# Reordering of the first feed-forward front: row scaling, gate and form fills, and the T-form subtractions on the Scalar and Vector engines

A Trainium2 kernel in raw Bass, reviewed for correctness before it was run.

## The reference

~~~python
import jax, jax.numpy as jnp
from jax import lax
import numpy as np
D_MODEL = 1024
BATCH = 1
SEQ = 1024
DEPTH = 1
D_FF = 2816
GLA_HEADS = 4
GLA_DK = D_MODEL // 2
GLA_DV = D_MODEL
GLA_HK = GLA_DK // GLA_HEADS
GLA_HV = GLA_DV // GLA_HEADS
GLA_GATE_RANK = 16
GLA_GATE_NORMALIZER = 16.0
GLA_CHUNK = 64
CONV_DIM = D_MODEL
CONV_WIDTH = 31
SPLIT_SIZES = (GLA_DK, GLA_DK, GLA_DV, GLA_GATE_RANK, GLA_DV, 2 * CONV_DIM, 2 * D_MODEL)
SPLIT_POINTS = tuple(int(s) for s in np.cumsum(SPLIT_SIZES)[:-1])
MIX_IN_WIDTH = int(sum(SPLIT_SIZES))
EPS = 1e-6
kernel_name = "hybrid_gla_conformer_conv_macaron"
def rms_norm(x, g):
    x32 = x.astype(jnp.float32)
    y = x32 * lax.rsqrt(jnp.mean(x32 * x32, axis=-1, keepdims=True) + EPS)
    return y.astype(x.dtype) * g
def layer_norm(x, g, b):
    x32 = x.astype(jnp.float32)
    mu = jnp.mean(x32, axis=-1, keepdims=True)
    var = jnp.mean(jnp.square(x32 - mu), axis=-1, keepdims=True)
    return ((x32 - mu) * lax.rsqrt(var + EPS)).astype(x.dtype) * g + b
def swiglu_ffn(h, w_in, w_out):
    gate, up = jnp.split(h @ w_in, 2, axis=-1)
    return (jax.nn.silu(gate) * up) @ w_out
def gla_chunked(q, k, v, log_a):
    B, S, H, HK = q.shape
    HV = v.shape[-1]
    n = S // GLA_CHUNK
    def to_chunks(t):
        return t.reshape(B, n, GLA_CHUNK, H, t.shape[-1]).transpose(1, 0, 3, 2, 4)
    qc, kc, vc = to_chunks(q), to_chunks(k), to_chunks(v)
    bc = jnp.cumsum(to_chunks(log_a), axis=-2)
    causal = jnp.tril(jnp.ones((GLA_CHUNK, GLA_CHUNK), dtype=bool))[:, :, None]
    def step(state, inp):
        q_, k_, v_, b_ = inp
        diff = b_[..., :, None, :] - b_[..., None, :, :]
        decay = jnp.exp(jnp.where(causal, diff, -jnp.inf))
        attn = jnp.einsum('bhik,bhjk,bhijk->bhij', q_, k_, decay)
        o = jnp.einsum('bhij,bhjv->bhiv', attn, v_) + jnp.einsum('bhik,bhkv->bhiv', q_ * jnp.exp(b_), state)
        b_last = b_[..., -1:, :]
        k_dec = k_ * jnp.exp(b_last - b_)
        state = jnp.exp(b_last[..., 0, :])[..., None] * state + jnp.einsum('bhjk,bhjv->bhkv', k_dec, v_)
        return state, o
    state0 = jnp.zeros((B, H, HK, HV), jnp.float32)
    _, o = lax.scan(step, state0, (qc, kc, vc, bc))
    return o.transpose(1, 0, 3, 2, 4).reshape(B, S, H, HV)
def causal_depthwise_conv(u, w, b):
    y = lax.conv_general_dilated(
        u, w[:, None, :].astype(u.dtype), window_strides=(1,), padding=((CONV_WIDTH - 1, 0),),
        dimension_numbers=('NWC', 'WIO', 'NWC'), feature_group_count=u.shape[-1])
    return y + b
def token_mixer(h, w_mix_in, gla_w_gate_up, gla_b_gate, gla_norm_g, gla_w_proj,
                conv_dw_w, conv_dw_b, conv_ln_g, conv_ln_b, conv_w_proj, w_mix_out):
    B, S, _ = h.shape
    z = h @ w_mix_in
    q, k, v, g_lr, og, cu, gates = jnp.split(z, SPLIT_POINTS, axis=-1)
    q = q.reshape(B, S, GLA_HEADS, GLA_HK).astype(jnp.float32) * (GLA_HK ** -0.5)
    k = k.reshape(B, S, GLA_HEADS, GLA_HK).astype(jnp.float32)
    v = v.reshape(B, S, GLA_HEADS, GLA_HV).astype(jnp.float32)
    gate_logit = (g_lr @ gla_w_gate_up + gla_b_gate).astype(jnp.float32)
    log_a = (jax.nn.log_sigmoid(gate_logit) / GLA_GATE_NORMALIZER).reshape(B, S, GLA_HEADS, GLA_HK)
    o = gla_chunked(q, k, v, log_a)
    o = rms_norm(o, gla_norm_g.astype(jnp.float32)).reshape(B, S, GLA_DV).astype(h.dtype)
    y_gla = (o * jax.nn.silu(og)) @ gla_w_proj
    ua, ub = jnp.split(cu, 2, axis=-1)
    u = ua * jax.nn.sigmoid(ub)
    u = causal_depthwise_conv(u, conv_dw_w, conv_dw_b)
    u = jax.nn.silu(layer_norm(u, conv_ln_g, conv_ln_b))
    y_conv = u @ conv_w_proj
    gate_a, gate_b = jnp.split(jax.nn.sigmoid(gates), 2, axis=-1)
    return (gate_a * y_gla + gate_b * y_conv) @ w_mix_out
def setup_inputs(seed: int = 0) -> dict:
    key = jax.random.key(seed)
    ks = jax.random.split(key, 24)
    f32 = jnp.float32
    L = DEPTH
    def nrm(k, shape, scale):
        return jax.random.normal(k, shape, f32) * scale
    def gain(k, shape):
        return 1.0 + 0.05 * jax.random.normal(k, shape, f32)
    return {
        "x": jax.random.normal(ks[0], (BATCH, SEQ, D_MODEL), f32),
        "ffn1_pre_g": gain(ks[1], (L, D_MODEL)),
        "ffn1_w_in": nrm(ks[2], (L, D_MODEL, 2 * D_FF), D_MODEL ** -0.5),
        "ffn1_w_out": nrm(ks[3], (L, D_FF, D_MODEL), D_FF ** -0.5),
        "ffn1_post_g": gain(ks[4], (L, D_MODEL)),
        "mix_pre_g": gain(ks[5], (L, D_MODEL)),
        "w_mix_in": nrm(ks[6], (L, D_MODEL, MIX_IN_WIDTH), D_MODEL ** -0.5),
        "gla_w_gate_up": nrm(ks[7], (L, GLA_GATE_RANK, GLA_DK), GLA_GATE_RANK ** -0.5),
        "gla_b_gate": nrm(ks[8], (L, GLA_DK), 0.1),
        "gla_norm_g": gain(ks[9], (L, GLA_HV)),
        "gla_w_proj": nrm(ks[10], (L, GLA_DV, D_MODEL), GLA_DV ** -0.5),
        "conv_dw_w": nrm(ks[11], (L, CONV_WIDTH, CONV_DIM), CONV_WIDTH ** -0.5),
        "conv_dw_b": nrm(ks[12], (L, CONV_DIM), 0.02),
        "conv_ln_g": gain(ks[13], (L, CONV_DIM)),
        "conv_ln_b": nrm(ks[14], (L, CONV_DIM), 0.02),
        "conv_w_proj": nrm(ks[15], (L, CONV_DIM, D_MODEL), CONV_DIM ** -0.5),
        "w_mix_out": nrm(ks[16], (L, D_MODEL, D_MODEL), D_MODEL ** -0.5),
        "mix_post_g": gain(ks[17], (L, D_MODEL)),
        "ffn2_pre_g": gain(ks[18], (L, D_MODEL)),
        "ffn2_w_in": nrm(ks[19], (L, D_MODEL, 2 * D_FF), D_MODEL ** -0.5),
        "ffn2_w_out": nrm(ks[20], (L, D_FF, D_MODEL), D_FF ** -0.5),
        "ffn2_post_g": gain(ks[21], (L, D_MODEL)),
    }
def reference(x, ffn1_pre_g, ffn1_w_in, ffn1_w_out, ffn1_post_g,
              mix_pre_g, w_mix_in, gla_w_gate_up, gla_b_gate, gla_norm_g, gla_w_proj,
              conv_dw_w, conv_dw_b, conv_ln_g, conv_ln_b, conv_w_proj, w_mix_out, mix_post_g,
              ffn2_pre_g, ffn2_w_in, ffn2_w_out, ffn2_post_g):
    for l in range(DEPTH):
        f = swiglu_ffn(rms_norm(x, ffn1_pre_g[l]), ffn1_w_in[l], ffn1_w_out[l])
        x = x + 0.5 * rms_norm(f, ffn1_post_g[l])
        m = token_mixer(rms_norm(x, mix_pre_g[l]), w_mix_in[l], gla_w_gate_up[l], gla_b_gate[l],
                        gla_norm_g[l], gla_w_proj[l], conv_dw_w[l], conv_dw_b[l], conv_ln_g[l],
                        conv_ln_b[l], conv_w_proj[l], w_mix_out[l])
        x = x + rms_norm(m, mix_post_g[l])
        f = swiglu_ffn(rms_norm(x, ffn2_pre_g[l]), ffn2_w_in[l], ffn2_w_out[l])
        x = x + 0.5 * rms_norm(f, ffn2_post_g[l])
    return x
_drawn_inputs = setup_inputs
def setup_inputs(seed=0):
    import zlib
    import numpy as np
    out = dict(_drawn_inputs(seed))
    spreads = {}
    factors = {'conv_dw_b': 2.878, 'conv_ln_b': 5.617, 'ffn2_post_g': 3.473}
    for name, (base, spread) in spreads.items():
        noise = np.random.default_rng([zlib.crc32(name.encode()), seed]).standard_normal(out[name].shape)
        drawn = base * np.exp(spread * noise) if base else spread * noise
        out[name] = __import__('jax').numpy.asarray(drawn.astype(out[name].dtype))
    for name, factor in factors.items():
        out[name] = (out[name] * factor).astype(out[name].dtype)
    return out
~~~

## The kernel before

This version passed the check below.

Parts that the change does not touch are left out, as marked.

~~~python
import concourse.bass as bass
from concourse import mybir
from contextlib import ExitStack
D, SEQ, DFF = 1024, 1024, 2816
HEADS, DK, DV, RANK = 4, 128, 256, 16
TAPS = 31
EPS = 1e-6
P = 128
KT = D // P
TT = SEQ // P
HALF = SEQ // 2
FB = DFF // P
C_Q, C_K, C_V = 0, HEADS * DK, 2 * HEADS * DK
C_LR = C_V + HEADS * DV
C_OG = C_LR + RANK
C_UA = C_OG + D
C_UB = C_UA + D
C_GA = C_UB + D
C_GB = C_GA + D
V_FFN1, V_MIX, V_FFN2, V_CB, V_LG, V_LB, V_BG, V_GN = 0, 8, 16, 24, 32, 40, 48, 52
VROWS = 54
S_HEAD = 0
S_GP = S_HEAD + 8 * HEADS
S_CP = S_GP + 4
S_END = S_CP + 4
U_X = 0
U_HEAD = 0
U_GP = U_HEAD + 16 * HEADS
U_CP = U_GP + 8
U_END = U_CP + 8
G_N1A = 0
G_N1B = G_N1A + 4
G_HEAD = G_N1B + 4
G_LN = G_HEAD + 16 * HEADS
G_CP = G_LN + 4
H_LG, H_KT, H_LV, H_DIAG, H_ST, H_O, H_OT = 0, 1, 2, 9, 10, 12, 14
PRODUCTS = {"P1": ("A11", "B11", "X"), "P2": ("A12", "B21", "X"), "P3": ("S4", "B22", "W"), "P4": ("A22", "T4", "X"),
            "P5": ("S1", "T1", "Z"), "P6": ("S2", "T2", "Y"), "P7": ("S3", "T3", "Y")}
ORDER = ("P1", "P6", "P5", "P2", "P7", "P3", "P4")
SLOTS = [PRODUCTS[p][0] for p in ORDER]
SUMS = ("S1", "S3", "S2", "S4")
FILLS = ("B11", "B21", "B12", "B22", "T1", "T2", "T3", "T4")
FRONT_P = (["G00", "U00", "G01", "U01", "G10", "U10", "G11", "U11"],
           ["G00", "P1", "U00", "P2", "G01", "U01", "P5", "P6", "P3", "P7", "P4"])
FRONT_W0 = [("A11", "A11"), ("A12", "A12"), ("A21", "S3"), ("A22", "A22")]
FRONT_W = [("A11", 0, "A11", None), ("A12", 0, "A12", None), ("A11", 1, "S2", None), ("A21", 0, "S3", None),
           ("A22", 0, "A22", None), ("A12", 1, "S4", None), ("S1", 1, "S1", None), ("S2", 1, "S2", "P1"),
           ("S4", 1, "S4", "P2"), ("S3", 1, "S3", "U01"), ("A22", 1, "A22", "U01")]
TAKES = ("U2", "U4", "C11", "U3", "C22", "C12", "C21")
FRONT_T = ["C11", "U2", "U4", "C12", "U3", "C22", "C21"]
N_H, N_X = 2 * FB, 32
P_BASE = (0, 7 * FB - 6, 14 * FB - 9)
W_BASE = (0, 7 * FB - 10, 14 * FB - 13)
T_BASE = (0, 7 * FB - 14, 14 * FB - 21)
S_BASE = (0, 4 * FB - 8)
C_BASE = (0, FB - 2)
O_EXTRA = 16
NM = FB // 2
OUT_ORDER = ("P1", "P6", "P5", "P7", "P4", "P3", "P2")
N_L = len(OUT_ORDER) * NM
F_A22, F_A12, F_A11, F_S1, F_S2, F_S3, F_S4 = range(1, 8)
OUT_FORM = {"P1": F_A11, "P6": F_S2, "P5": F_S1, "P7": F_S3, "P4": F_A22, "P3": F_S4, "P2": F_A12}
OUT_RAW = {"P1": (0, 0), "P6": (1, 1), "P5": None, "P7": (1, 1), "P4": (1, 0), "P3": (1, 1), "P2": (1, 0)}
SUMMED = ("P1", "P6", "P7", "P4")
TAIL = {"P2": 4}
DRAINED = {"P1": 0, "P6": 4, "P5": 8, "P7": 12, "P4": 20, "P3": 24, "P2": 28}
N_TSUM, N_OUT, N_DRAIN = len(SUMMED) * NM, 4 * len(OUT_ORDER), 32
RAWS, SETS = 4, 4
N_FREED = sum(NM - TAIL.get(p, 1) for p in OUT_ORDER)
def products_done(n, j, name):
    if isinstance(j, int) and j < 2:
        return P_BASE[n] + FRONT_P[n].index(name) + 1
    return P_BASE[n] + 7 * j - (3 if n else 6) + ORDER.index(name) + 1
def taken_by(n, j, name):
    if isinstance(j, int) and j < 2:
        return T_BASE[n] + FRONT_T.index(name) + 1
    return T_BASE[n] + 7 * (j - 2 + n) + TAKES.index(name) + 1
def forms_done(n, j, name):
    if n == 0 and isinstance(j, int) and j == 2:
        return W_BASE[n] + 4 + FRONT_W2.index(name) + 1
    if isinstance(j, int) and j < 2:
        front = [f[:2] for f in FRONT_W].index((name, j)) if n else [f[0] for f in FRONT_W0].index(name)
        return W_BASE[n] + front + 1
    return W_BASE[n] + 7 * j - (3 if n else 10) + SLOTS.index(name) + 1
def fills_of(n, form):
    return N_X * n + 4 * (FILLS if n else XT_FILLS).index(form)
def out_step(l):
    return OUT_ORDER[l // NM], l % NM
def raw_landed(n, l):
    count = lambda x: 1 if OUT_RAW[out_step(x)[0]] is None else 2
    mine = [count(x) for x in range(N_L) if x % RAWS == l % RAWS]
    return 16 * (n * sum(mine) + sum(count(x) for x in range(l % RAWS, l + 1, RAWS)))
def summed(n, l):
    name, m = out_step(l)
    return N_TSUM * n + NM * SUMMED.index(name) + m + 1
def whole_steps(l):
    return sum(1 for x in range(l) if x % NM < NM - TAIL.get(OUT_ORDER[x // NM], 1))
CPLACE = [0, 1, 2, 5, 6, 7, 3, 4]
GP_KS = list(range(KT))
OT_EARLY = KT - 2
CT_KS = [7, 3, 0, 1, 2, 4, 5, 6]
OUT_KS = [0, 5, 1, 2, 3, 4, 6, 7]
POOL_TILES = (1, 3, 5)
def multiplied(q, t):
    tiles = [(a, b) for a in range(3) for b in POOL_TILES if b < 4 or a == 1]
    return tiles.index((q, t)) + 1
XT_FILLS = ("B11", "B21", "B12", "B22", "T2", "T1", "T3", "T4")
XT_SUMS = ("T1", "T3", "T2", "T4")
XT_PIECE = {"B12": 0, "T3": 0, "B21": 1, "T4": 1, "B11": 2, "T1": 2, "B22": 3, "T2": 3}
FRONT_W2 = ("S2", "S1", "A11", "A12", "S3", "S4", "A22")
XT_PARTS = (((0, 1), (1, 2), (2, 4), (4, 6), (6, 8)), ((0, 2), (2, 4), (4, 6), (6, 8)))
def xt_piece(half, k):
    return XT_PIECE[f"B{k // 4 + 1}{half + 1}"]
def xt_part(half, k):
    return next(i for i, (a, b) in enumerate(XT_PARTS[half]) if a <= k < b)
J_OG0, J_OG1, J_QK, J_V, J_CA, J_CB, J_G0, J_G1 = range(8)
def build(nc, x, ffn1_w_in, ffn1_w_out, ffn1_post_g, w_mix_in, gla_w_gate_up, gla_w_proj, conv_w_proj,
          w_mix_out, mix_post_g, ffn2_pre_g, ffn2_w_in, ffn2_w_out, ffn2_post_g, xt_c_in, cols_c, taps_c,
          ident_c, masks_c, out):
    F32, FR, U8 = mybir.dt.float32, mybir.dt.float32r, mybir.dt.uint8
    ACT, ALU = mybir.ActivationFunctionType, mybir.AluOpType
    ds = bass.ds
    ctx = ExitStack()
    def ktiles(w):
        return w[0, :, :].rearrange("(k p) n -> p k n", p=P)
    w1v, w2v, wmv = ktiles(ffn1_w_in), ktiles(ffn2_w_in), ktiles(w_mix_in)
    wgv, wcv = ktiles(gla_w_proj), ktiles(conv_w_proj)
    o1v, o2v, omv = ktiles(ffn1_w_out), ktiles(ffn2_w_out), ktiles(w_mix_out)
    xv = x[0, :, :].rearrange("(t p) n -> p t n", p=P)
    outv = out[0, :, :].rearrange("(t p) n -> p t n", p=P)
    def scratch(name, shape):
        return nc.dram_tensor(name, shape, F32, kind="Internal").ap()
    x1_d = scratch("x1_d", (P, TT, D))
    x2_d = scratch("x2_d", (P, TT, D))
    gate_d = scratch("gate_d", (2, KT, P, SEQ))
    ot_d = scratch("ot_d", (KT, P, SEQ))
    c_d = scratch("c_d", (KT, P, SEQ))
    m_d = scratch("m_d", (KT, P, SEQ))
    f_d = scratch("f_d", (NM, P, 8, HALF))
    with ctx:
        BASE = -(-nc.sbuf_base // 32) * 32
        def at(name, kb, shape, dt=F32):
            return nc.alloc_sbuf_tensor_at(name, shape, dt, offset=BASE + int(kb * 1024))
        XH = at("XH", 0, [P, KT, SEQ], FR)
        XL = at("XL", 32, [P, KT, SEQ], FR)
        w_raw = at("w_raw", 64, [P, 2, KT, 256])
        w_h = at("w_h", 80, [P, 2, KT, 256], FR)
        w_l = at("w_l", 96, [P, 2, KT, 256], FR)
        FACC = at("FACC", 112, [P, TT * D])
        HW = [at(f"HW{half}", kb, [P, KT, 2, HALF], FR) for half, kb in enumerate((112, 144))]
        XT = at("XT", 112, [P, 4, 4, HALF])
        XN = at("XN", 32, [P, 2, 4, HALF])
        E = at("E_front", 100, [P, 2, HALF])
        sq_x = at("sq_x", 160, [P, 4, HALF])
        s_x = at("s_x", 176, [P, 2, HALF])
        XN0 = at("XN0", 64, [P, 4, HALF])
        W0 = at("W0", 72, [P, 2, KT, P])
        diag_x = at("diag_x", 180, [P, 2, HALF])
        x_row = at("x_row", 168, [P, 2, HALF])
        o_raw = at("o_raw", 176, [P, 2, D])
        o_h = [at(f"o_h{k}", kb, [P, D], FR) for k, kb in enumerate((64, 0, 8, 16, 24, 72, 192.25, 200.25))]
        o_l = [at(f"o_l{k}", kb, [P, D], FR) for k, kb in enumerate((68, 4, 12, 20, 28, 76, 196.25, 108))]
# ... lines 163 to 169 left out
        XF = {f: (at(f"{f}h", kb, [P, 4, HALF], FR), at(f"{f}l", kb + 8, [P, 4, HALF], FR))
              for f, kb in {"B21": 0, "B22": 16, "T3": 32, "T1": 64, "B11": 144, "T2": 160, "T4": 176}.items()}
        XF["B12"] = (at("B12h", 176, [P, 4, HALF], FR), at("B12l", 184, [P, 4, HALF], FR))
        pw = at("pw", 48, [P, 2, 2, KT, P])
# ... lines 174 to 180 left out
        s_buf = at("s_buf", 112, [P, 4, HALF])
        T1 = at("T1_out", 0, [P, NM, HALF])
        T2 = at("T2_out", 22, [P, NM, HALF])
        B12 = at("B12_out", 64, [P, NM, HALF])
        f_raw = at("f_raw", 144, [P, RAWS, 2, HALF])
# ... lines 186 to 191 left out
        R = at("R", 128, [P, 3, SEQ])
        ON = at("ON", 128, [P, TT, DV])
# ... lines 194 to 205 left out
        CB = at("CB", 144, [P, KT, SEQ])
        OTF = [[at(f"OTF{half}{k}", kb, [P, HALF]) for k, kb in enumerate(kbs)] for half, kbs in enumerate((
# ... lines 208 to 221 left out
        PU = nc.alloc_psum_tensor("PU", [P, 2, 2, 512], F32)
        PG = nc.alloc_psum_tensor("PG", [P, 2, 1024], F32)
        GL, CACC = PG[:, 0, :], PG[:, 1, :]
        BANK = {"X": [PU[:, p, 0, :] for p in range(2)], "Y": [PU[:, p, 1, :] for p in range(2)],
                "Z": [PG[:, p, 0:512] for p in range(2)], "W": [PG[:, p, 512:1024] for p in range(2)]}
        TB = {f: [BANK["Z"][0], BANK["W"][0], BANK["X"][0], BANK["Y"][0]] if f in ("T3", "T4") else
              [BANK["Z"][0], BANK["W"][0], BANK["W"][1], BANK["Y"][1]] for f in FILLS}
        OUTB = [[PG[:, 0, 0:512], PG[:, 0, 512:1024]], [PG[:, 1, 0:512], PG[:, 1, 512:1024]],
                [PU[:, 0, 0, :], PU[:, 0, 1, :]], [PU[:, 1, 0, :], PU[:, 1, 1, :]]]
        XB = [PU[:, 0, 0, :], PU[:, 0, 1, :], PU[:, 1, 1, :], PU[:, 1, 0, :]]
        YB = [PG[:, 0, 0:512], PG[:, 0, 512:1024], PG[:, 1, 0:512], PG[:, 1, 512:1024]]
        MIXB = [OUTB[0], OUTB[1], OUTB[3], OUTB[2]]
# ... lines 234 to 238 left out
        def norm_place(form):
            places = {"B11": XN0[:, :, :], "B12": XN[:, 0, :, :], "B22": XN[:, 1, :, :]}
            return places[form] if form in places else XT[:, XT_PIECE[form], :, :]
        def sem(name):
            return ctx.enter_context(nc.semaphore(name))
# ... lines 244 to 265 left out
        xt_in = [[sem(f"xt_in{half}{i}") for i in range(len(c))] for half, c in enumerate(XT_PARTS)]
        w0_in, w0_ready, xsq, xsq_sum, x_var, x_eps, x_rstd, x_diag, x_rows, row_copied = [sem(n) for n in (
            "w0_in", "w0_ready", "xsq", "xsq_sum", "x_var", "x_eps", "x_rstd", "x_diag", "x_rows", "row_copied")]
        g_scaled, g_half, x_norm, x_t = sem("g_scaled"), sem("g_half"), sem("x_norm"), sem("x_t")
        x_full = [sem(f"x_full{b}") for b in range(3)]
        sq_half, half_eps, pre_half = sem("sq_half"), sem("half_eps"), sem("pre_half")
# ... lines 272 to 562 left out
        def _(pe):
# ... lines 564 to 701 left out
            def x_transposes(n, form):
                tile0 = {"B11": 0, "B21": 0, "B12": 4, "B22": 4, "T1": 0, "T2": 4, "T3": 4, "T4": 0}[form]
                f0 = {"B11": 0, "B21": 4, "B12": 0, "B22": 4, "T1": 0, "T2": 4, "T3": 0, "T4": 4}[form]
                ready = {"B11": (xn_ready, 12), "B12": (xn_ready, 16), "T1": (t12_sum, 4),
                         "T2": (t12_sum, 8), "T3": (t34_sum, 4), "T4": (t34_sum, 8)}
                if form in ("B11", "B21"):
                    pe.wait_ge(y_drained, 14 if form == "B11" else 16)
                if form in ready:
                    pe.wait_ge(*ready[form])
                for k in range(4):
                    r = fills_of(n, form) + k
                    if form == "T3" and k == 2:
                        pe.wait_ge(gated1, FB * n + 1)
                    elif form == "T3" and k == 3:
                        pe.wait_ge(hid_ready, N_H * n + 2)
                    elif form != "B11":
                        pe.wait_ge(x_lo, r - 3)
                    for j in range(4):
# ... lines 720 to 741 left out
            def x_spread(half):
                pe.wait_ge(x_diag, half + 1)
                pe.matmul(BANK["YW"[half]][1], ones_m[:, :], diag_x[:, half, :], start=True, stop=True).then_inc(x_rows, 1)
            def pair_block(up, half, bank):
                if up:
# ... lines 747 to 780 left out
            def hidden_phase(n):
                def front(name):
                    form, xform, _ = PRODUCTS[name]
                    slot = {f[:2]: f[2] for f in FRONT_W}[(form, 1)]
                    product(n, name, 1, 1, slot, fills_of(n, xform))
                x_transposes(n, "B11")
                x_transposes(n, "B21")
                whole(n, 0, 0)
                front("P1")
# ... lines 790 to 793 left out
                whole(n, 1, 0)
                x_transposes(n, "T1")
                whole(n, 1, 1)
                x_transposes(n, "T2")
                front("P5")
                x_transposes(n, "T3")
                front("P6")
                x_transposes(n, "T4")
                front("P3")
                front("P7")
# ... lines 804 to 1029 left out
        def _(act):
            A = act.activation
# ... lines 1032 to 1113 left out
            def x_fill(n, form, ks=range(4)):
                if form == "T4":
                    act.wait_ge(p_done, products_done(n, 0, "U01"))
                for k in ks:
# ... lines 1118 to 1133 left out
                A((sb1, u3)[half][:, 0, :], BANK["X"][0], ACT.Silu).then_inc((gated0, gated1)[half], 1)
            def hidden_pair(n, j, par, ahead, extra=None, copy=True):
                def following(name):
                    if ahead:
                        done = products_done(n, j, next(p for p in ORDER if PRODUCTS[p][0] == name))
                        form(n, name, ahead, 1 - par, None, done)
                    elif extra and name in extra:
                        extra[name]()
                if copy:
                    copy_p1(n, j, par)
                following("A11")
                following("S2")
                following("S1")
                following("A12")
                gate0(n, j, par)
                following("S3")
                following("S4")
                gate1(n, j, par)
                following("A22")
            def x_square(half, k):
                act.wait_ge(xt_in[half][xt_part(half, k)], 16)
                i = KT * half + k
                if i >= 4:
                    act.wait_ge(xsq_sum, 7 * ((i - 4) // KT) + max((i - 4) % KT, 1))
                A(sq_x[:, i % 4, :], XT[:, xt_piece(half, k), k % 4, :], ACT.Square).then_inc(xsq, 1)
            def xt_fill(form):
                src = norm_place(form)
                if form == "T4":
                    act.wait_ge(p_done, products_done(0, 1, "U11"))
                for k in range(4):
                    if form[0] == "B":
                        act.wait_ge(x_norm, fills_of(0, form) + k + 1)
                    elif k == 0:
                        act.wait_ge(x_t, XT_SUMS.index(form) + 1)
                    A(XF[form][0][:, k, :], src[:, k, :], ACT.Copy).then_inc(x_hi, 1)
            def copy_row(half):
                act.wait_ge(x_rows, half + 1)
                A(x_row[:, half, :], BANK["YW"[half]][1], ACT.Copy).then_inc(row_copied, 1)
            def raw_gate(half):
                act.wait_ge(g_scaled, half + 1)
                buf = (sb1, u3)[half][:, 0, :]
                A(buf, buf, ACT.Silu).then_inc((gated0, gated1)[half], 1)
            def pair_gate(half):
                act.wait_ge(p_done, products_done(0, 1, f"G1{half}"))
                A((sb1, u3)[half][:, 1, :], BANK["XZ"[half]][1], ACT.Silu).then_inc((gated0, gated1)[half], 1)
            def form0(i):
                name, slot = FRONT_W0[i]
                form(0, name, 1, 1, slot)
            def first_front():
                act.wait_ge(cols_in, 16)
                for half in range(2):
                    for k in range(KT):
                        x_square(half, k)
                copy_row(0)
                raw_gate(0)
                for i in range(4):
                    form0(i)
                xt_fill("B11")
                copy_row(1)
                xt_fill("B21")
                raw_gate(1)
                xt_fill("B12")
                xt_fill("B22")
                pair_gate(0)
                form(0, "S2", 2, 0)
                form(0, "S1", 2, 0)
                xt_fill("T2")
                form(0, "A11", 2, 0, None, products_done(0, 1, "G11"))
                pair_gate(1)
                xt_fill("T1")
                form(0, "A12", 2, 0, None, products_done(0, 1, "G11"))
                xt_fill("T3")
                form(0, "S3", 2, 0, None, products_done(0, 1, "U11"))
                copy_p1(0, 2, 0)
                act.wait_ge(s_part, 4)
                act.wait_ge(e_stored, 16)
                form(0, "S4", 2, 0)
                xt_fill("T4")
                form(0, "A22", 2, 0, None, products_done(0, 1, "U11"))
                act.wait_ge(o_stored, 32)
                hidden_pair(0, 2, 0, 3, None, False)
                hidden_pair(0, 3, 1, 4)
            def hidden_phase(n):
                if n:
                    form(n, "A11", 2, 0, None, products_done(n, 0, "G01"))
                    form(n, "S2", 2, 0, None, products_done(n, 1, "P6"))
                    form(n, "S1", 2, 0, None, products_done(n, 1, "P5"))
                    form(n, "A12", 2, 0, None, products_done(n, 0, "G01"))
                    form(n, "S3", 2, 0, None, products_done(n, 1, "P7"))
                    form(n, "S4", 2, 0, None, products_done(n, 1, "P3"))
                    gate1(n, 1, 1)
                    form(n, "A22", 2, 0, None, products_done(n, 1, "P4"))
                    act.wait_ge(s_part, 4 * NM * n + 4)
                else:
                    first_front()
                with act.Fori(1 if n else 2, FB // 2 - 1) as i:
                    hidden_pair(n, 2 * i, 0, (i, 2 * i + 1))
                    hidden_pair(n, 2 * i + 1, 1, (i + 1, 2 * i + 2))
                hidden_pair(n, FB - 2, 0, FB - 1)
                hidden_pair(n, FB - 1, 1, None, {"S3": lambda: step_hi(n, 0), "A22": lambda: step_hi(n, 1)})
            def set_free(n, l):
                name, m = out_step(l)
                if m < NM - TAIL.get(name, 1):
                    act.wait_ge(step_done, N_FREED * n + whole_steps(l + 1))
                else:
                    act.wait_ge(o_done, N_OUT * n + 4 * (l // NM) + 4)
            def step_hi(n, l):
                name, m = out_step(l)
                r, s = l % RAWS, l % SETS
                act.wait_ge(f_full[r], raw_landed(n, l))
                if name in ("P6", "P7", "P4"):
                    act.wait_ge(t_sum, summed(n, l))
                if l < 2:
                    act.wait_ge(p_done, products_done(n, FB - 1, "P6"))
                elif l < SETS:
                    act.wait_ge(p_done, P_BASE[n + 1])
                    if l == 3:
                        act.wait_ge(hid_ready, N_H * (n + 1))
                else:
                    set_free(n, l - SETS)
                if name in ("P6", "P5"):
                    if name == "P5":
                        act.wait_ge(t_sum, N_TSUM * n + m + 1)
                    A(f_h[s][:, 0, :], f_raw[:, r, 0, :], ACT.Copy)
                    A(f_h[s][:, 1, :], (T2 if name == "P6" else T1)[:, m, :], ACT.Copy).then_inc(f_hi, 1)
                else:
                    A(f_h[s][:, :, :], f_raw[:, r, :, :], ACT.Copy).then_inc(f_hi, 1)
            def out_phase(n, q):
                for l in range(2, N_L):
                    step_hi(n, l)
                    if 59 <= l < 63:
                        square1(l - 59, q, o_drained, N_DRAIN * n + DRAINED["P4"] + l - 58)
# ... lines 1266 to 1280 left out
            def front_rest(n):
# ... lines 1282 to 1288 left out
                whole_gate(n, 1)
                x_fill(n, "T1")
                front_forms(n, 9, 11)
                x_fill(n, "T2")
                x_fill(n, "T3")
                x_fill(n, "T4")
            hidden_phase(0)
            def s2(t):
# ... lines 1297 to 1505 left out
            s1(4), s2(4), s1(5), s2(5), s1(6)
            x_fill(1, "B11")
            s2(6), s1(7)
            x_fill(1, "B21")
            s2(7)
            front_rest(1)
# ... lines 1512 to 1516 left out
        def _(dve):
            TT_, STT, TS = dve.tensor_tensor, dve.scalar_tensor_tensor, dve.tensor_scalar
# ... lines 1519 to 1673 left out
            def hidden_phase(n):
                evens = hid[:, 0, 0, :], hid[:, 0, 1, :]
                if n:
                    take(n, 1, 1, "U2")
                    take(n, 1, 1, "U4")
                    x_rest(n, "T4")
                    sums(n, 2, 0, 1)
                    for name in ("C12", "U3", "C22", "C21"):
# ... lines 1682 to 1698 left out
            def step_sum(n, l):
# ... lines 1700 to 1704 left out
                if name == "P1":
                    dve.wait_ge(b12_full[m // 4], 16 * (n + 1))
                    dve.wait_ge(p_done, P_BASE[n + 1])
                    op = TT_(T1[:, m, :], B12[:, m, :], b, ALU.subtract)
                elif name == "P6":
                    dve.wait_ge(t_sum, N_TSUM * n + m + 1)
                    op = TT_(T2[:, m, :], b, T1[:, m, :], ALU.subtract)
                elif name == "P7":
                    op = TT_(b, b, B12[:, m, :], ALU.subtract)
                else:
                    dve.wait_ge(t_sum, N_TSUM * n + NM + m + 1)
                    op = TT_(b, b, T2[:, m, :], ALU.subtract)
                op.then_inc(t_sum, 1)
            def step_lo(n, l):
# ... lines 1719 to 1721 left out
                if name in ("P6", "P5"):
                    TT_(f_l[s][:, 0, :], f_raw[:, r, 0, :], f_h[s][:, 0, :], ALU.subtract)
                    TT_(f_l[s][:, 1, :], (T2 if name == "P6" else T1)[:, m, :], f_h[s][:, 1, :], ALU.subtract)\
                        .then_inc(f_lo, 1)
                else:
# ... lines 1727 to 1753 left out
                else:
                    op = TT_(c11, bank, c11, ALU.add)
                op.then_inc(o_drained, 1)
            def out_phase(n, q):
                step_sum(n, 0)
                step_lo(n, 2)
                step_sum(n, 1)
                step_sum(n, 2)
                for l in range(3, N_L):
                    if l < NM:
                        step_lo(n, l)
                        step_sum(n, l)
                        if 4 <= l < 8:
                            hidden_sums(n, NM - 1, (hid[:, 0, 0, :], hid[:, 0, 1, :]), (l - 4,))
                        if l == NM - 1:
                            step_sum(n, NM)
                    else:
                        if l + 1 < N_L:
                            step_sum(n, l + 1)
                        step_lo(n, l)
                    for name, at_l in (("P1", 13), ("P6", 24), ("P5", 35), ("P7", 46), ("P4", 57), ("P3", 68)):
                        if l == at_l:
                            for t in range(4):
                                drain(n, name, t)
                    if l in (61, 63, 65, 67):
                        post((l - 61) // 2, q)
                    if 71 <= l < 75:
                        gain_half(l - 67, q, 1)
            def w0_scale(i):
                up, k = ((0, slice(0, 4)), (0, slice(4, 8)), (1, slice(0, 8)))[i]
                w = W0[:, up, k, :]
                g = cols[:, V_FFN1 + k.start:V_FFN1 + k.stop].rearrange("p (k a) -> p k a", a=1)
                TT_(w, w, g.to_broadcast([P, k.stop - k.start, P]), ALU.mult).then_inc(w0_ready, 1)
            def xsq_add(half, k):
                dve.wait_ge(xsq, KT * half + k + 1)
                if k > 1:
                    dve.wait_ge(xsq_sum, 7 * half + k - 1)
                first = sq_x[:, (KT * half) % 4, :] if k == 1 else s_x[:, half, :]
                TT_(s_x[:, half, :], first, sq_x[:, (KT * half + k) % 4, :], ALU.add).then_inc(xsq_sum, 1)
            def x_eps_add(half):
                dve.wait_ge(x_var, half + 1)
                TS(st[:, 8 * half:8 * half + 4], BANK["YW"[half]][1][:, 0:4], EPS, None, ALU.add).then_inc(x_eps, 1)
            def x_diagonal(half):
                dve.wait_ge(x_rstd, half + 1)
                for c in range(4):
                    last = TS(diag_x[:, half, c * P:(c + 1) * P], ident[:, :], st[:, 8 * half + 4 + c:8 * half + 5 + c],
                              float(D), ALU.mult, ALU.mult)
                last.then_inc(x_diag, 1)
            def g_scale(half):
                dve.wait_ge(row_copied, half + 1)
                dve.wait_ge(p_done, products_done(0, 0, f"G0{half}"))
                TT_((sb1, u3)[half][:, 0, :], BANK["XZ"[half]][0], x_row[:, half, :], ALU.mult).then_inc(g_scaled, 1)
            def xt_norm(form):
                half, k0 = int(form[2]) - 1, 4 * (int(form[1]) - 1)
                if form == "B21":
                    dve.wait_ge(p_done, products_done(0, 0, "U00"))
                for k in range(4):
                    x = XT[:, XT_PIECE[form], k, :]
                    STT(norm_place(form)[:, k, :], x, cols[:, V_FFN1 + k0 + k:V_FFN1 + k0 + k + 1], BANK["YW"[half]][1], ALU.mult, ALU.mult)\
                        .then_inc(x_norm, 1)
            def xt_rest(form):
                src = norm_place(form)
                dve.wait_ge(x_hi, fills_of(0, form) + 4)
                hi, lo = XF[form]
                TT_(lo[:, :, :], src, hi[:, :, :], ALU.subtract).then_inc(x_lo, 4)
            def xt_sum(form):
                t1, t2, t3, t4 = (XT[:, XT_PIECE[f], :, :] for f in ("T1", "T2", "T3", "T4"))
                dst, a, b = {"T1": (t1, XN[:, 0, :, :], XN0[:, :, :]), "T3": (t3, XN[:, 1, :, :], XN[:, 0, :, :]),
                             "T2": (t2, XN[:, 1, :, :], t1), "T4": (t4, t4, t2)}[form]
                if form == "T1":
                    dve.wait_ge(x_norm, 16)
                elif form == "T3":
                    dve.wait_ge(p_done, products_done(0, 0, "U01"))
                elif form == "T2":
                    dve.wait_ge(x_t, 1)
                else:
                    dve.wait_ge(x_t, 3)
                TT_(dst, a, b, ALU.subtract).then_inc(x_t, 1)
            def form_rest(name):
                dve.wait_ge(form_hi, forms_done(0, 2, name))
                i = SLOTS.index(name)
                TT_(ws[:, i, 1, :, :], form_source(name, 0), ws[:, i, 0, :, :], ALU.subtract).then_inc(form_lo, 1)
            def raw_hidden(half):
                dve.wait_ge((gated0, gated1)[half], 1)
                buf = (sb1, u3)[half][:, 0, :]
                TT_(buf, BANK["YW"[half]][1], buf, ALU.mult).then_inc(g_half, 1)
                dve.wait_ge(g_half, half + 1)
                dve.wait_ge(p_done, products_done(0, 0, f"U0{half}"))
                TT_(E[:, half, :], BANK["YW"[half]][0], buf, ALU.mult).then_inc(hid_ready, 1)
            def pair_hidden(half):
                done_product(0, 1, f"U1{half}")
                dve.wait_ge((gated0, gated1)[half], 2)
                buf = (sb1, u3)[half][:, 1, :]
                TT_(buf, BANK["YW"[half]][1], buf, ALU.mult).then_inc(hid_ready, 1)
            def first_front():
                dve.wait_ge(cols_in, 16)
                dve.wait_ge(w0_in, 16)
                w0_scale(0)
                dve.wait_ge(gate_full[0], 16)
                w0_scale(1)
                for k in range(1, 6):
                    xsq_add(0, k)
                dve.wait_ge(up_full[0], 16)
                w0_scale(2)
                xsq_add(0, 6), xsq_add(0, 7)
                x_eps_add(0)
                for k in range(1, 4):
                    xsq_add(1, k)
                dve.wait_ge(ident_in, 16)
                x_diagonal(0)
                for k in range(4, 8):
                    xsq_add(1, k)
                g_scale(0)
                xt_norm("B11")
                x_eps_add(1)
                xt_norm("B21")
                x_diagonal(1)
                xt_rest("B11")
                xt_rest("B21")
                g_scale(1)
                raw_hidden(0)
                xt_norm("B12")
                xt_norm("B22")
                xt_rest("B12")
                xt_rest("B22")
                raw_hidden(1)
                xt_sum("T1")
                xt_sum("T3")
                xt_sum("T2")
                pair_hidden(0)
                xt_rest("T2")
                dve.wait_ge(form_lo, forms_done(0, 2, "S1"))
                form_rest("A11")
                xt_rest("T1")
                pair_hidden(1)
                form_rest("A12")
                xt_rest("T3")
                form_rest("S3")
                dve.wait_ge(x_lo, fills_of(0, "T1") + 4)
                take(0, 2, 0, "U2")
                dve.wait_ge(x_lo, fills_of(0, "T3") + 4)
                hidden_sums(0, 0, (E[:, 0, :], E[:, 1, :]), range(4), (sb1[:, 1, :], u3[:, 1, :]))
                take(0, 2, 0, "U4")
                form_rest("S4")
                xt_sum("T4")
                take(0, 2, 0, "C11")
                xt_rest("T4")
                form_rest("A22")
                dve.wait_ge(o_stored, 32)
                dve.wait_ge(e_stored, 16)
                sums(0, 3, 1, 1)
                hidden_pair(0, 2, 0, False, 3)
                sums(0, 4, 0, 2)
                hidden_pair(0, 3, 1)
                hidden_sums(0, 1, (hid[:, 0, 0, :], hid[:, 0, 1, :]))
            def front_rest(n):
                for t in range(4):
                    t1_sum(n, t)
                sums(n, 1, 1, 0)
                x_rest(n, "B12")
                x_rest(n, "B22")
                whole_hidden(n, 0)
                take(n, 1, 1, "C11")
                for t in range(4):
                    t2_sum(n, t)
                x_rest(n, "T1")
                whole_hidden(n, 1)
                x_rest(n, "T2")
                x_rest(n, "T3")
            hidden_phase(0)
            out_phase(0, 0)
            def n1_fill(half, fps):
                fill(lambda p, b: PG[:, p, b * 512:(b + 1) * 512], g_free, V_MIX, half, 0, fps)
            n1_fill(0, (0, 1))
            drain(0, "P2", 0), gain_half(4, 0, 0)
            drain(0, "P2", 1), post_halves(4, 0), gain_half(5, 0, 0)
            n1_fill(0, (2, 3))
            drain(0, "P2", 2), post_halves(5, 0), gain_half(6, 0, 0)
            drain(0, "P2", 3), post_halves(6, 0), gain_half(7, 0, 0), post_halves(7, 0)
            dve.wait_ge(const_set, 3)
            dve.wait_ge(taps_in, 16)
            dve.wait_ge(mask_in, 16)
            dve.memset(A_sb[:, :, :], 0.0).then_inc(gla_zero, 1)
            for a in range(2):
                dve.memset(ub[:, a, 0:TAPS - 1], 0.0).then_inc(conv_free, 1)
            n1_fill(1, range(4))
            dve.memset(S_sb[:, 0, :], 0.0).then_inc(gla_zero, 1)
            bc = b_sb[:, :].rearrange("p (c n) -> p c n", n=P)
            def taps(h, a, first, last):
                per = 2 * TAPS - 1
                for w in range(first, last):
                    tap = cw[:, ds(8 * w + a + 2 * h, 1)]
                    for half in range(2):
                        n = 2 * w + half
                        tok = slice(half * HALF, (half + 1) * HALF)
                        src = ub[:, a, half * HALF + w:half * HALF + w + HALF]
                        if w == 0:
                            dve.wait_ge(pool_mul, 8 * h + 6 + 2 * a)
                            op = TS(CACC[:, tok], src, tap, cols[:, ds(V_CB + a + 2 * h, 1)], ALU.mult, ALU.add)
# ... lines 1953 to 2162 left out
            mix_drain(1, 3)
            x_rest(1, "B11")
            pre(6)
            x_rest(1, "B21")
            post(7, 1)
            pre(7)
# ... lines 2169 to 2176 left out
        def _(pool):
            PT, PS = pool.tensor_tensor, pool.tensor_scalar
# ... lines 2179 to 2401 left out
INPUTS = ["x", "ffn1_w_in", "ffn1_w_out", "ffn1_post_g", "w_mix_in", "gla_w_gate_up", "gla_w_proj", "conv_w_proj",
          "w_mix_out", "mix_post_g", "ffn2_pre_g", "ffn2_w_in", "ffn2_w_out", "ffn2_post_g"]
COLUMNS = ((V_FFN1, "ffn1_pre_g"), (V_MIX, "mix_pre_g"), (V_FFN2, "ffn2_pre_g"), (V_CB, "conv_dw_b"),
           (V_LG, "conv_ln_g"), (V_LB, "conv_ln_b"), (V_BG, "gla_b_gate"), (V_GN, "gla_norm_g"))
def kernel(**inputs):
# ... lines 2407 to 2422 left out
    args = [nc.dram_tensor(n, a.shape, mybir.dt.from_np(a.dtype), kind="ExternalInput").ap() for n, a in arrays.items()]
    out = nc.dram_tensor("out_dram", (1, SEQ, D), mybir.dt.float32, kind="ExternalOutput").ap()
# ... lines 2425 to 2428 left out
~~~

## The change

The change shortens the start of the first feed-forward phase. The normalised B11 and B21 forms no longer queue behind the raw gate's scaling, so `xt_norm("B11")` starts on the broadcast row itself and the Scalar engine splits both forms before `raw_gate(0)`. T2 is computed before T3 because its fill is needed first. T4 is computed and filled earlier, so that the last product of the block does not wait for it.

~~~diff
--- before.py
+++ after.py
@@ -104,9 +104,9 @@
 def multiplied(q, t):
     tiles = [(a, b) for a in range(3) for b in POOL_TILES if b < 4 or a == 1]
     return tiles.index((q, t)) + 1
 XT_FILLS = ("B11", "B21", "B12", "B22", "T2", "T1", "T3", "T4")
-XT_SUMS = ("T1", "T3", "T2", "T4")
+XT_SUMS = ("T1", "T2", "T3", "T4")
 XT_PIECE = {"B12": 0, "T3": 0, "B21": 1, "T4": 1, "B11": 2, "T1": 2, "B22": 3, "T2": 3}
 FRONT_W2 = ("S2", "S1", "A11", "A12", "S3", "S4", "A22")
 XT_PARTS = (((0, 1), (1, 2), (2, 4), (4, 6), (6, 8)), ((0, 2), (2, 4), (4, 6), (6, 8)))
 def xt_piece(half, k):
@@ -1184,14 +1184,14 @@
                 for half in range(2):
                     for k in range(KT):
                         x_square(half, k)
                 copy_row(0)
-                raw_gate(0)
                 for i in range(4):
                     form0(i)
                 xt_fill("B11")
+                xt_fill("B21")
+                raw_gate(0)
                 copy_row(1)
-                xt_fill("B21")
                 raw_gate(1)
                 xt_fill("B12")
                 xt_fill("B22")
                 pair_gate(0)
@@ -1204,12 +1204,12 @@
                 form(0, "A12", 2, 0, None, products_done(0, 1, "G11"))
                 xt_fill("T3")
                 form(0, "S3", 2, 0, None, products_done(0, 1, "U11"))
                 copy_p1(0, 2, 0)
+                xt_fill("T4")
                 act.wait_ge(s_part, 4)
                 act.wait_ge(e_stored, 16)
                 form(0, "S4", 2, 0)
-                xt_fill("T4")
                 form(0, "A22", 2, 0, None, products_done(0, 1, "U11"))
                 act.wait_ge(o_stored, 32)
                 hidden_pair(0, 2, 0, 3, None, False)
                 hidden_pair(0, 3, 1, 4)
@@ -1804,9 +1804,11 @@
                 dve.wait_ge(p_done, products_done(0, 0, f"G0{half}"))
                 TT_((sb1, u3)[half][:, 0, :], BANK["XZ"[half]][0], x_row[:, half, :], ALU.mult).then_inc(g_scaled, 1)
             def xt_norm(form):
                 half, k0 = int(form[2]) - 1, 4 * (int(form[1]) - 1)
-                if form == "B21":
+                if form == "B11":
+                    dve.wait_ge(x_rows, 1)
+                elif form == "B21":
                     dve.wait_ge(p_done, products_done(0, 0, "U00"))
                 for k in range(4):
                     x = XT[:, XT_PIECE[form], k, :]
                     STT(norm_place(form)[:, k, :], x, cols[:, V_FFN1 + k0 + k:V_FFN1 + k0 + k + 1], BANK["YW"[half]][1], ALU.mult, ALU.mult)\
@@ -1821,14 +1823,13 @@
                 dst, a, b = {"T1": (t1, XN[:, 0, :, :], XN0[:, :, :]), "T3": (t3, XN[:, 1, :, :], XN[:, 0, :, :]),
                              "T2": (t2, XN[:, 1, :, :], t1), "T4": (t4, t4, t2)}[form]
                 if form == "T1":
                     dve.wait_ge(x_norm, 16)
-                elif form == "T3":
+                elif form == "T2":
                     dve.wait_ge(p_done, products_done(0, 0, "U01"))
-                elif form == "T2":
                     dve.wait_ge(x_t, 1)
-                else:
-                    dve.wait_ge(x_t, 3)
+                elif form == "T4":
+                    dve.wait_ge(x_t, 2)
                 TT_(dst, a, b, ALU.subtract).then_inc(x_t, 1)
             def form_rest(name):
                 dve.wait_ge(form_hi, forms_done(0, 2, name))
                 i = SLOTS.index(name)
@@ -1862,13 +1863,13 @@
                 dve.wait_ge(ident_in, 16)
                 x_diagonal(0)
                 for k in range(4, 8):
                     xsq_add(1, k)
-                g_scale(0)
                 xt_norm("B11")
                 x_eps_add(1)
                 xt_norm("B21")
                 x_diagonal(1)
+                g_scale(0)
                 xt_rest("B11")
                 xt_rest("B21")
                 g_scale(1)
                 raw_hidden(0)
@@ -1877,10 +1878,10 @@
                 xt_rest("B12")
                 xt_rest("B22")
                 raw_hidden(1)
                 xt_sum("T1")
+                xt_sum("T2")
                 xt_sum("T3")
-                xt_sum("T2")
                 pair_hidden(0)
                 xt_rest("T2")
                 dve.wait_ge(form_lo, forms_done(0, 2, "S1"))
                 form_rest("A11")
@@ -1890,13 +1891,13 @@
                 xt_rest("T3")
                 form_rest("S3")
                 dve.wait_ge(x_lo, fills_of(0, "T1") + 4)
                 take(0, 2, 0, "U2")
+                xt_sum("T4")
                 dve.wait_ge(x_lo, fills_of(0, "T3") + 4)
                 hidden_sums(0, 0, (E[:, 0, :], E[:, 1, :]), range(4), (sb1[:, 1, :], u3[:, 1, :]))
                 take(0, 2, 0, "U4")
                 form_rest("S4")
-                xt_sum("T4")
                 take(0, 2, 0, "C11")
                 xt_rest("T4")
                 form_rest("A22")
                 dve.wait_ge(o_stored, 32)
~~~

## The check

The check is the build for the chip, then a run in the instruction-level simulator with its race detector on. The run must end, and the outputs must be finite and agree with the reference within bounds. The ways it can end:

A. it passes
B. a data race: two accesses to the same memory (SBUF, PSUM or DRAM) that nothing orders, a PSUM bank conflict among them
C. a semaphore race: a wait that different increments can meet, or an increment or clear that is not ordered with a wait and can change what the wait sees
D. deadlock or hang: instructions wait on each other for ever, whether the build finds the cycle, the simulator stops, or the run times out
E. NaN or inf turns up in an output or on the way
F. wrong values: finite, but they differ from the reference by more than the check allows
G. a read of memory that was never written or still holds another tile's data, or an access out of bounds
H. the build refuses the kernel: no space, an operand or instruction that the hardware rules do not allow, or a check of the builder such as low-precision accumulation
I. the chip stops the program with an error

## The review, before the run

**T sums.** `XT_SUMS` becomes T1, T2, T3, T4.
- `xt_fill` waits `XT_SUMS.index(form) + 1`, giving T1 1, T2 2, T3 3, T4 4. This matches the new Vector order.
- T2 overwrites piece 3, the raw B22 that G01 and U01 read. The U01 wait moved with it.
- T3 overwrites piece 0 later on the same queue, so that wait covers it too.
- T2 reads T1 after `x_t >= 1`, and T4 reads T2 after `x_t >= 2`. Both counts are right.

**T3's form over XN.** T3 hi/lo at 32..48 KB covers `XN`, which T1, T2 and T3 read. The fill now waits for 3, so all three reads are over. Safe.

**T4 earlier.**
- It rewrites piece 1, the normalised B21. The Scalar read of B21 ended before `xt_rest("B21")` passed `x_hi` 8.
- The Vector read is covered by the `x_lo` wait for T1, which is 24.
- T4 hi at 176 KB shares bytes with B12. `xt_fill("T4")` waits for U11, the last pair block using B12.
- Pieces 1 and 3 already had to live until the later T4 sum, so U2, U4 and `hidden_sums` cannot use them.

**Deadlock around T4.** The Scalar engine needs `x_t` 4 before `form(0, "S4", 2, 0)`. The Vector engine reaches `xt_sum("T4")` after form S3 and take U2. U2 needs `copy_p1`, which precedes the T4 fill, and P6, which needs S2 and T2. `s_part` 4 comes from `hidden_sums`, before `form_rest("S4")`. No cycle.

**Deadlock at the front.** Before `g_scale(0)` the Vector engine needs `x_rows` 1, `x_var` 2, U00 and `x_rstd` 2. None should need `g_scaled`. `copy_row(0)` runs before any new wait on the Scalar engine. `copy_row(1)` follows `raw_gate(0)`, whose `g_scaled` 1 comes after `x_diag` 2. No cycle in the visible code.

**Buffers moved past each other.** `form0` reads raw weights and writes weight slots that do not depend on `raw_gate(0)`. `g_scale(0)` still precedes `xt_rest("B11")`, so `x_lo` 4 still implies that the X bank was read. U10's bank is safe if the tensor engine waits on `g_half`, since `raw_hidden(0)` follows `g_scale(0)`, which waits for `row_copied`.

**Least trusted place: the Y bank holding the broadcast row of half 0.** `BANK["Y"][1]` is `PU[:, 1, 1, :]`, exactly one 2 KiB bank on all partitions.
- `x_spread(0)` writes it and increments `x_rows`.
- The Scalar engine reads it in `copy_row(0)` after `act.wait_ge(x_rows, half + 1)`.
- The Vector engine reads it in `xt_norm("B11")`, now after `dve.wait_ge(x_rows, 1)`.

Before the change, `g_scale(0)` stood in front of `xt_norm("B11")`, and its `dve.wait_ge(row_copied, half + 1)` put the Scalar read first. Now `g_scale(0)` comes after B11, B21 and `x_diagonal(1)`. All eight STT reads lie before the first wait on `row_copied`.

Other paths do not order the pair. The `xsq` wait of 16 covers only squares issued before `copy_row(0)`. Nothing on the Scalar side waits for `x_norm` before the copy. Half 1 stays ordered, because `g_scale(1)` still precedes `xt_norm("B12")`.

The new wait protects the row's values, since both accesses are reads, but not the bank. The Trainium skill's PSUM page says that two engines in one bank and quadrant at once collide, Scalar read against Vector read included. By estimated timing the copy often ends while `xsq_add(1, 7)` runs, but that is not an order. A detector that works from semaphores and treats the bank as exclusive would report it. One that ignores read pairs would not, and then the version should pass.

**Numerics.** The same subtractions run on the same operands; only their order changes.

A 40%, B 51%, C 1%, D 4%, E 1%, F 1%, G 1%, H 0.5%, I 0.5%

Forecast: B

## The result

The version failed with a data race.

~~~text
PsumBankConflict: PSUM bank conflict (core 0): DVE READ(PU) and the earlier Activation READ(PU) both use PSUM bank 3, partitions 0-31, and nothing orders them: the earlier instruction is Activation instruction #17 and engine DVE is only synchronized with Activation instructions through #16. Two engines may not access one 2048-byte PSUM bank within the same 32-partition quadrant at the same time, reads included and whether or not their bytes overlap (here partitions 0-127 on Activation and 0-127 on DVE): the bank is one single-ported RAM per partition and the hardware does not arbitrate. On trn2 the NEFF runs to completion and NRT reports TRAINIUM_NC_ERROR_TYPE_PSUM_COLLISION (NRT_EXEC_COMPLETED_WITH_ERR, code 1004), a colliding read can return corrupted data and a colliding Activation or DVE write is mostly dropped; measured for every pairing of a PE write, an Activation read or write and a DVE read or write in one block, clean across quadrants and across banks. Order the two with a semaphore wait, or put them on different banks. (neuron-cc's scheduler fences such pairs, in a pass concourse does not run; Tile serializes the accesses to each PSUM bank.)
Prior Instruction I-8178 : ACT Activation wait:S[x_rows]>=1 out=[dt.float32@x_row_65_set:[[1024, 128], [1, 512]]] in=[dt.float32@PU_set+1536:[[2048, 128], [1, 512]], 0, 1, 0] func=ActivationFunctionType.Copy  update:S[row_copied]++1
Current Instruction I-10477 : DVE TensorScalarPtr wait:S[x_rows]>=1 out=[dt.float32@XN0_62_set:[[2048, 128], [1, 512]]] in=[dt.float32@XT_57_set+4096:[[8192, 128], [1, 512]], dt.float32@cols_170_set:[[64, 128], [1, 1]], dt.float32@PU_set+1536:[[2048, 128], [1, 512]]] op0=AluOpType.mult reverse0=False op1=AluOpType.mult reverse1=False apply_transpose=False is_tensor_scalar_addr=False is_scalar_tensor_tensor=True is_tensor_tensor_scan=False negate_second_output=False  update:S[x_norm]++1
~~~

## The repair

A later version passed the same check. Against the failing version:

~~~diff
--- before.py
+++ after.py
@@ -1800,19 +1800,19 @@
                               float(D), ALU.mult, ALU.mult)
                 last.then_inc(x_diag, 1)
             def g_scale(half):
                 dve.wait_ge(row_copied, half + 1)
                 dve.wait_ge(p_done, products_done(0, 0, f"G0{half}"))
                 TT_((sb1, u3)[half][:, 0, :], BANK["XZ"[half]][0], x_row[:, half, :], ALU.mult).then_inc(g_scaled, 1)
             def xt_norm(form):
                 half, k0 = int(form[2]) - 1, 4 * (int(form[1]) - 1)
                 if form == "B11":
-                    dve.wait_ge(x_rows, 1)
+                    dve.wait_ge(row_copied, 1)
                 elif form == "B21":
                     dve.wait_ge(p_done, products_done(0, 0, "U00"))
                 for k in range(4):
                     x = XT[:, XT_PIECE[form], k, :]
                     STT(norm_place(form)[:, k, :], x, cols[:, V_FFN1 + k0 + k:V_FFN1 + k0 + k + 1], BANK["YW"[half]][1], ALU.mult, ALU.mult)\
                         .then_inc(x_norm, 1)
             def xt_rest(form):
                 src = norm_place(form)
                 dve.wait_ge(x_hi, fills_of(0, form) + 4)
~~~

## Why

**The fault.** Bank 3 of `PU` is read by two engines with no order between them. `BANK["Y"][1]` is `PU[:, 1, 1, :]`. Its offset is 1 × 1024 + 1 × 512 = 1536 fp32 elements, and 1536 / 512 = 3, so it is bank 3. Both instructions in the message read `PU_set+1536` over 512 elements on 128 partitions.

- The prior instruction is `copy_row(0)` on the Scalar engine. It is a Copy into `x_row` that waits for `x_rows` 1 and increments `row_copied`.
- The current instruction is the first STT of `xt_norm("B11")` on the Vector engine. Its destination is `XN0`, and its `XT_57_set+4096` is piece 2, k = 0, since 2 × 4 × 512 = 4096. It also waits for `x_rows` 1.

Both are released by the same event, the matmul of `x_spread(0)`. That wait orders each reader after the writer but does not order the readers against each other.

**What removed the order.** Before the change, `first_front` on the Vector engine ran `g_scale(0)` directly before `xt_norm("B11")`. `g_scale` opens with `dve.wait_ge(row_copied, half + 1)`, which put the Scalar read first. The change moved `g_scale(0)` behind `xt_norm("B21")` and `x_diagonal(1)`. It gave `xt_norm("B11")` the new line `dve.wait_ge(x_rows, 1)`. That line replaces the protection of the row's value but not the separation of the two readers.

**The numbers in the message.** The message says that the Vector engine knows the Scalar engine only through instruction #16 and that the copy is #17. This fits the code. `first_front` on the Scalar engine issues 2 × 8 = 16 squares and then `copy_row(0)`. The last Vector wait on them is `xsq_add(1, 7)`, which asks for `xsq` 8 + 7 + 1 = 16. The exact numbering rests on no other Scalar activation coming earlier, and some lines are left out.

**The repair.** One line changes: `dve.wait_ge(x_rows, 1)` becomes `dve.wait_ge(row_copied, 1)`.

- `row_copied` is incremented by the Scalar copy itself, so its value 1 means that the copy has completed.
- The copy waited for `x_rows` 1, so the row is also written by then, and the old wait is not needed.
- The other three STTs of B11 and the four of B21 follow on the same Vector queue.
- No cycle arises in the lines shown. `copy_row(0)` follows only the squares on the Scalar queue, and the Vector adds that free their buffers stand before `xt_norm("B11")`.

This is a cure and not a silencing of the check, because it orders the two accesses. Part of the intended gain can remain. `xt_norm("B11")` still no longer queues behind the multiply of `g_scale(0)`.

The rest of the change needed no repair. The new T2, T3 and T4 order, the earlier `xt_fill("T4")`, and the moved `raw_gate(0)` have nothing to do with the fault. They and the moved `g_scale(0)`, whose wait had carried the order, all stand unchanged in the version that passed. Half 1 was never exposed, because `g_scale(1)` waits for `row_copied` 2 before `xt_norm("B12")`.

**Not settled.** The message says that nothing orders the pair. It does not say that the two reads overlapped in simulated time. Whether the later reads of B11 and B21 would each have been reported is also not shown.

## On a chip

It can do harm on a chip whenever the two reads overlap. The Trainium skill's PSUM page reports that a ScalarE read against a VectorE read in one bank and quadrant raises `PSUM_COLLISION` (status 1004) and mostly returns wrong data to colliding readers, which here could spoil `x_row` or the B11 form. Whether the timing on a chip would bring the two reads together is not shown.

## The review in hindsight

The forecast was right, and so was the place. The deciding step was following what `g_scale(0)` carried with it when it moved: "its `dve.wait_ge(row_copied, half + 1)` put the Scalar read first." The review then checked whether `xsq` or `x_norm` replaced that order, and found that `xsq` 16 covers only the squares. The message's #16 and #17 agree with this.

The real flaw is the weight left on A, 40%, which came from "One that ignores read pairs would not, and then the version should pass." The review had already cited the PSUM page, which counts reads against reads as a collision, and the check's own wording puts bank conflicts among the races. Nothing shown supported a detector that exempts reads.

Its closed points on the T sums, the T4 buffers and the front order agree with the later pass. Those lines stayed unchanged in the version that passed.

## What to carry to other kernels

When an instruction is moved past others, list every wait it carries, and ask which later instructions on that queue depended on each one. A new wait on the producer restores the order against the write, but not against another engine that reads the same PSUM bank. On PSUM, treat two readers on different engines as a conflict in the same bank and quadrant, and order the second after the first has completed, for example by a semaphore that the first reader itself increments.
